# A change to a kernel

A Trainium2 kernel in raw Bass. Each change is traced through the code before it is run; then its result is given, and at the end why.

## The inputs

From the reference program:

~~~python
D_MODEL = 1024
BATCH = 1
SEQ = 1024
DEPTH = 2
DEC_BATCH = 8
DEC_SEQ = 1
PAST_LEN = 4096
PAGE_SIZE = 128
HEAD_DIM = 64
N_Q_HEADS = 8
N_KV_HEADS = 2
Q_PER_KV = N_Q_HEADS // N_KV_HEADS
ATTN_DIM = N_Q_HEADS * HEAD_DIM
KV_DIM = N_KV_HEADS * HEAD_DIM
CONV_GROUPS = 8
CONV_DIM = CONV_GROUPS * HEAD_DIM
MIX_DIM = ATTN_DIM + CONV_DIM
IN_DIM = ATTN_DIM + 2 * KV_DIM + 3 * CONV_DIM
WINDOW = 128
ATTN_BLOCK = 128
CONV_K = 3
ROPE_THETA = 10000.0
N_GROUPS = 4
EXPERTS_PER_GROUP = 8
N_EXPERTS = N_GROUPS * EXPERTS_PER_GROUP
TOP_K = 2
D_EXPERT = 512
MOE_BLOCK = 256
LN_EPS = 1e-5
DEEPNORM_ALPHA = (2 * DEPTH) ** 0.25
DEEPNORM_BETA = (8 * DEPTH) ** -0.25
kernel_name = 'hymba_swa_sinkconv_hmoe_step'
_drawn_inputs = setup_inputs
def setup_inputs(seed: int = 0) -> dict:
    key = jax.random.key(seed)
    ks = jax.random.split(key, 20)
    def nrm(k, shape, scale):
        return jax.random.normal(k, shape, jnp.float32) * scale
    buf = min(WINDOW, PAST_LEN)
    return {
        'x_prompt': nrm(ks[0], (BATCH, SEQ, D_MODEL), 1.0),
        'x_sample': nrm(ks[1], (DEC_BATCH, DEC_SEQ, D_MODEL), 1.0),
        'cache_k_win': nrm(ks[2], (DEPTH, DEC_BATCH, buf, N_KV_HEADS, HEAD_DIM), 1.0),
        'cache_v_win': nrm(ks[3], (DEPTH, DEC_BATCH, buf, N_KV_HEADS, HEAD_DIM), 1.0),
        'state_conv': nrm(ks[4], (DEPTH, DEC_BATCH, CONV_K - 1, CONV_DIM), 1.0),
        'w_in': nrm(ks[5], (DEPTH, D_MODEL, IN_DIM), D_MODEL ** -0.5),
        'w_o': nrm(ks[6], (DEPTH, MIX_DIM, D_MODEL), MIX_DIM ** -0.5 * DEEPNORM_BETA),
        'attn_sinks': nrm(ks[7], (DEPTH, N_Q_HEADS), 0.5),
        'conv_w': nrm(ks[8], (DEPTH, CONV_K, CONV_DIM), CONV_K ** -0.5),
        'ln1_g': 1.0 + nrm(ks[9], (DEPTH, D_MODEL), 0.02),
        'ln1_b': nrm(ks[10], (DEPTH, D_MODEL), 0.02),
        'w_router_group': nrm(ks[11], (DEPTH, D_MODEL, N_GROUPS), D_MODEL ** -0.5),
        'b_router_group': nrm(ks[12], (DEPTH, N_GROUPS), 0.01),
        'w_router_expert': nrm(ks[13], (DEPTH, D_MODEL, N_EXPERTS), D_MODEL ** -0.5),
        'b_router_expert': nrm(ks[14], (DEPTH, N_EXPERTS), 0.01),
        'w_gate': nrm(ks[15], (DEPTH, N_EXPERTS, D_MODEL, D_EXPERT), D_MODEL ** -0.5),
        'w_up': nrm(ks[16], (DEPTH, N_EXPERTS, D_MODEL, D_EXPERT), D_MODEL ** -0.5),
        'w_down': nrm(ks[17], (DEPTH, N_EXPERTS, D_EXPERT, D_MODEL), D_EXPERT ** -0.5 * DEEPNORM_BETA),
        'ln2_g': 1.0 + nrm(ks[18], (DEPTH, D_MODEL), 0.02),
        'ln2_b': nrm(ks[19], (DEPTH, D_MODEL), 0.02),
    }
def setup_inputs(seed=0):
    import zlib
    import numpy as np
    out = dict(_drawn_inputs(seed))
    spreads = {}
    factors = {'attn_sinks': 42.527, 'b_router_expert': 16.948, 'b_router_group': 8.0}
    for name, (base, spread) in spreads.items():
        noise = np.random.default_rng([zlib.crc32(name.encode()), seed]).standard_normal(out[name].shape)
        drawn = base * np.exp(spread * noise) if base else spread * noise
        out[name] = __import__('jax').numpy.asarray(drawn.astype(out[name].dtype))
    for name, factor in factors.items():
        out[name] = (out[name] * factor).astype(out[name].dtype)
    return out
~~~

## The kernel

This version passes the check below. Parts that the changes do not touch are left out, as marked.

~~~python
from contextlib import ExitStack, contextmanager
import numpy as np
import concourse.bass as bass
from concourse import mybir
F32 = mybir.dt.float32
I32 = mybir.dt.int32
ALU = mybir.AluOpType
ACT = mybir.ActivationFunctionType
AX = mybir.AxisListType
P = 128
DM = 1024
KD = DM // P
# ... lines 13 to 21 left out
NE = NG * NE_G
DE = 512
FD = DE // P
# ... lines 25 to 27 left out
CH = T // 3
NCH = 3
OVER = 22
FIRST = 2
# ... lines 32 to 44 stand in the diff
EPS2 = EPS / ALPHA ** 2
OVER_STEPS = 27
BIG = 1e30
BASE = 2
BY_POOL = ("xg_in0", "xg_in1", "sc_out0", "sc_out1", "ov_x", "ov_sc")
# ... lines 50 to 52 left out
def settle(eng, passed):
    eng.sem_inc(passed, 1)
# ... lines 55 to 77 left out
def build(nc, a):
    ctx = ExitStack()
    with ctx:
# ... lines 81 to 84 left out
        def ds(i, n):
            return bass.ds(i, n)
        ident = sb("ident", [P, P])
# ... lines 88 to 108 left out
        gates = sb("gates", [P, NBLK])
# ... lines 110 to 134 left out
        arena = sb("arena", [P, 40960])
# ... lines 136 to 189 left out
        before = ws(288, NT, NE)
# ... lines 191 to 199 left out
        gq = ws(1216, NE, parts=HALF)
# ... lines 201 to 206 left out
        wg = (at(8256, KD, DE), at(32336, KD, DE), at(0, KD, DE))
        wu = (at(12352, KD, DE), at(36432, KD, DE), at(4096, KD, DE))
        wd = (at(16448, FD, DM), at(20544, FD, DM))
        wg_half, wu_half = ([[w.rearrange("p k (f q j) -> p k q f j", q=2, j=2)[:, :, q] for q in range(2)] for w in ws3]
                            for ws3 in (wg, wu))
        xg = at(24656, 2, DM)
        xg_by_row = [xg[:, n].rearrange("t (p k) -> t k p", k=KD) for n in range(2)]
# ... lines 214 to 220 stand in the diff
        hidq = ws(1504, 256, parts=HALF)
        hidq_by_row = hidq.rearrange("t (f j) -> t j f", j=2)
# ... lines 223 to 227 left out
        ps = ctx.enter_context(nc.psum_tensor("ps", [P, 8, 512], F32))
        s = {n: sem(n) for n in (
            "const_in", "init", "copied", "ident_in", "xt_mm", "xt_a", "x2_ready", "x2_out", "l2_stat", "l2_rstd", "l2_sum", "l2_mean", "l2_square",
            *(f"l2_in{t}" for t in range(NT)), "w_in0", "w_in1", "w_in2", "proj_mm", "act_ev", "rot_used",
            "cos_done", "rope_done", "conv_done", "state_in", "state_set", "stage_done", "gate_staged", "v_t", "v_ev",
            "s_mm", "sm_ready", "p_ready", "p_norm", "pt_mm", "pt_ev", "pv_mm", "pv_half", "ot_half", "ot_ev", "wo_in",
            "wo_mm", "xr_in0", "xr_in1", "ln_stat", "ln_rstd", "ln_add", "x1_ready",
            "x1_out0", "x1_out1", "x1t_mm", "x1t_a", "x1t_d", "rt_mm", "lg_ev", "lnp_in", "smp_in",
            "smp_q", "smp_s", "smp_max", "smp_p", "smp_n", "smp_t", "smp_pt", "smp_o", "smp_sel", "smp_ot", "smp_mix",
            "small_out", "rk_m", "rk_c", "rk_r", "rk_inv", "idx_ready", "rk_total", "rk_count", "rk_perm", "rk_order",
# ... lines 238 to 244 stand in the diff
        N_CONST = 17
        block = ctx.enter_context(nc.Block())
        SIGNALS = {
# ... lines 248 to 251 left out
            "tensor": (
                "dn_mm", "gu_mm", "gq_mm", "ht_mm", "ov_dn", "ov_gu", "ov_xt", "ov_inv", "proj_mm", "rk_count", "rk_order", "rk_turned", "rk_ranked", "pt_mm", "pv_half", "pv_mm", "rk_c", "rk_inv",
# ... lines 254 to 260 stand in the diff
                "ln_stat", "p_norm", "ov_h", "ov_y", "rk_m", "rk_r", "rk_soft", "rope_done",
                "rot_used", "sm_ready", "smp_max", "smp_mix", "smp_p", "rk_total", "rk_perm", "rk_found", "rk_foundT",
                "order_ready", "ranked_ready", "rk_done", "ov_m", "ov_idx", "smp_pt", "smp_sel", "v_ev", "x1_ready", "x1t_d", "xg_d",
                "y_d"),
# ... lines 265 to 272 left out
        def _(sp):
# ... lines 274 to 304 left out
            for l in range(DEPTH):
# ... lines 306 to 330 left out
                def x1_out(b, slot, rows, pos):
                    sp.wait_ge(s["x1_ready"], BASE + NT * l + pos + 1)
                    settle(sp, s["sp_passed"])
                    for dst in (a["xs1"], a["ytok"][0]):
                        sp.dma_start(dst[ds(b * P, rows), :], x1[0:rows, slot]).then_inc(s[f"x1_out{slot}"], 16)
# ... lines 336 to 355 left out
                for i in range(3):
                    for slot in range(2):
# ... lines 358 to 364 stand in the diff
                    sp.dma_start(wu[slot], a["w_up"][l, e].rearrange("(p k) f -> p k f", p=P)
                                 ).then_inc(s[f"wu_in{slot}"], 16)
                def down_in(n, slot, e):
                    sp.wait_ge(s["dn_mm"], BASE + NE * l + n + 1)
                    settle(sp, s["sp_passed"])
                    sp.dma_start(wd[slot], a["w_down"][l, e].rearrange("(p k) f -> p k f", p=P)
                                 ).then_inc(s[f"wd_in{slot}"], 16)
# ... lines 372 to 390 left out
                sp.wait_ge(s["x1_out1"], BASE + 32 * 4 * (l + 1))
# ... lines 392 to 402 stand in the diff
                for slot in range(2):
                    sp.wait_ge(s[f"xg_in{slot}"], 16 * (NE // 2 * l + 1))
# ... lines 405 to 412 left out
                with sp.If(sp.value_load(over[0:1, OVER:OVER + 1], min_val=0, max_val=OVER) > 0):
                    sp.wait_ge(s["dn_mm"], BASE + NE * (l + 1) + 2)
# ... lines 415 to 428 left out
                sp.wait_ge(s["sc_out0"], 16 * (NE // 2) * (l + 1))
                sp.wait_ge(s["sc_out1"], 16 * (NE // 2) * (l + 1))
# ... lines 431 to 446 left out
        def _(pe):
            raise_to_base(pe, "tensor")
            mm = nc.tensor.matmul
# ... lines 450 to 456 stand in the diff
            settle(pe, s["pe_passed"])
            for l in range(DEPTH):
# ... lines 459 to 468 left out
                def first_project(c, ch, needs):
                    i = NCH * ch + c
                    pe.wait_ge(s[f"w_in{c}"], BASE + 16 * (6 * l + 1))
                    pe.wait_ge(s["act_ev"], BASE + NTILE * NCH * l + 6 + max(i - 2, 0))
# ... lines 473 to 711 left out
                mm(ps[:, 3, 96:96 + NE], ones[0:NE], dplace, start=True, stop=True).then_inc(s["rk_order"], 1)
                pe.wait_ge(s["rk_found"], BASE + l + 1)
                settle(pe, s["pe_passed"])
                tr(ps[0:64, 2, 128:256], found, ident[:]).then_inc(s["rk_turned"], 1)
                pe.wait_ge(s["rk_foundT"], BASE + l + 1)
                settle(pe, s["pe_passed"])
                mm(ps[:, 2, 256:320], foundT, perm, start=True, stop=True).then_inc(s["rk_ranked"], 1)
# ... lines 719 to 727 stand in the diff
                        settle(pe, s["pe_passed"])
                    for k in range(KD):
# ... lines 730 to 861 stand in the diff
                with pe.If(pe.value_load(over[0:1, OVER:OVER + 1], min_val=0, max_val=OVER) > 0):
                    pe.wait_ge(s["ov_m"], BASE + l + 1)
                    settle(pe, s["pe_passed"])
                    for i in range(2 * NT):
                        last = mm(ps[:, 0, 0:2 * OVER], over_slot[:, i], over_block[:, i].rearrange("p q n -> p (q n)"),
# ... lines 867 to 870 left out
                    pe.wait_ge(s["y_a"], BASE + NE * (l + 1))
                    pe.wait_ge(s["y_d"], BASE + NE * (l + 1))
                    settle(pe, s["pe_passed"])
                    with pe.Fori(0, OVER) as o:
# ... lines 875 to 879 left out
                        pe.wait_ge(s["ov_xa"], BASE + n + 1)
# ... lines 881 to 899 left out
        def _(act):
            raise_to_base(act, "scalar")
            act.sem_inc(s["xt_a"], 2)
            act.sem_inc(s["act_ev"], 6)
            for l in range(DEPTH):
# ... lines 905 to 979 left out
                def ot_evict(b, slot):
                    act.wait_ge(s["pv_mm"], BASE + NB * l + b + 1)
                    act.wait_ge(s["wo_mm"], BASE + NT * l + b + 2)
                    nc.scalar.copy(mixT[:, slot, 0:4].rearrange("p k t -> p (k t)"), ps[:, 5, :]
                                   ).then_inc(s["ot_ev"], 1)
                def weights_exp(part, tiles):
                    act.wait_ge(s["rk_soft"], BASE + 2 * l + part + 1)
                    nc.scalar.activation(g5[:, tiles], g5[:, tiles], ACT.Exp).then_inc(s["rk_exp"], 1)
# ... lines 988 to 1001 left out
                x1t_evict(7, P)
# ... lines 1003 to 1042 stand in the diff
                    if rows == MID:
                        for t in range(4):
                            last = nc.scalar.copy(ys[HALF:MID, slot, t * 256:(t + 1) * 256],
# ... lines 1046 to 1076 stand in the diff
                        act.wait_ge(s["ov_xt"], BASE + n + 1)
                        nc.scalar.copy(xgT[:, 0].rearrange("p k t -> p (k t)"),
                                       ps[:, 0:2, :].rearrange("p a b -> p (a b)")).then_inc(s["ov_xa"], 1)
                        act.wait_ge(s["ov_gu"], BASE + n + 1)
                        nc.scalar.activation(sg, ps[:, 2, :], ACT.Silu
                                             ).then_inc(s["ov_silu"], 1)
                with act.Else():
                    act.sem_inc(s["ov_xa"], OVER)
                    act.sem_inc(s["ov_silu"], OVER)
                def added2(t):
# ... lines 1087 to 1089 left out
                    act.wait_ge(s["l2_sum"], BASE + t - 1)
                    nc.scalar.activation(passed_over[r, 0], xin[t][r], ACT.Copy, accum_out=sums[r, t % 4, 0:1]
                                         ).then_inc(s["l2_sum"], 1)
                def mean2(t):
                    r = slice(0, P if t < NB else NS)
                    act.wait_ge(s["l2_sum"], BASE + t)
                    nc.scalar.mul(sums[r, t % 4, 1:2], sums[r, t % 4, 0:1], -1.0 / DM).then_inc(s["l2_mean"], 1)
                def squared2(t):
                    r = slice(0, P if t < NB else NS)
                    act.wait_ge(s["l2_mean"], BASE + t)
                    act.wait_ge(s["l2_square"], BASE + t - 1)
                    nc.scalar.activation(passed_over[r, 1], xin[t][r], ACT.Square, bias=sums[r, t % 4, 1:2],
                                         accum_out=sums[r, t % 4, 2:3]).then_inc(s["l2_square"], 1)
# ... lines 1103 to 1111 left out
        def _(dve):
# ... lines 1113 to 1150 left out
            for l in range(DEPTH):
                for i, (r, ch) in enumerate(ROTATED):
                    cols = slice(ch * CH, (ch + 1) * CH)
# ... lines 1154 to 1239 left out
                def residual(pos, slot, rows, turn):
# ... lines 1241 to 1245 left out
                    if rows < P:
                        for n in range(4):
                            cols = slice(n * 256, (n + 1) * 256)
# ... lines 1249 to 1360 left out
                def placed(tiles, part, bank):
# ... lines 1362 to 1364 left out
                    first, second = gate[:, 0, tiles], gate[:, 1, tiles]
# ... lines 1366 to 1426 left out
                step.mark(v.tensor_scalar(gates[:, FIRST:NE], ps[:, 2, 256 + NE + FIRST:256 + 2 * NE], 1.0 / ALPHA, None, ALU.mult))
                as_rows(slice(FIRST, NE), ps[:, 2, 256 + FIRST:256 + NE])
# ... lines 1429 to 1482 stand in the diff
                op(v.memset(past[:, 0:FIRST], 0.0))
# ... lines 1484 to 1497 left out
                op(v.tensor_copy(over[:], over_f[:]))
# ... lines 1499 to 1520 stand in the diff
                    settle(dve, s["dve_passed"])
                    home, base, cap, lo, low, hi, col = (ork[:, n] for n in range(7))
# ... lines 1523 to 1606 left out
        def _(pool):
# ... lines 1608 to 1612 left out
            for l in range(DEPTH):
                for i, (r, ch) in enumerate(ROTATED):
                    cols = slice(ch * CH, (ch + 1) * CH)
# ... lines 1616 to 1643 left out
                def stage_gate(pos, dst, b, cols):
# ... lines 1645 to 1647 left out
                    g.tensor_copy(dst, gT[:, :, ds(b * P, cols)]).then_inc(s["gate_staged"], 1)
# ... lines 1649 to 1672 left out
                inverse1(6, P)
# ... lines 1674 to 1697 stand in the diff
                                         in_=ys[0:rows, slot], in_offset=None, compute_op=ALU.add,
                                         bounds_check=T - 1, oob_is_err=False).then_inc(s[f"sc_out{slot}"], 16)
                pool.wait_ge(s["idx_ready"], BASE + l + 1)
                pool.wait_ge(s["x1_out0"], BASE + 32 * 5 * (l + 1))
# ... lines 1702 to 1737 stand in the diff
                    pool.wait_ge(s["xg_mm"], BASE + NE * (l + 1) + 2)
                    for slot in range(2):
                        pool.wait_ge(s[f"sc_out{slot}"], 16 * (NE // 2) * (l + 1))
# ... lines 1741 to 1744 left out
                    with pool.Fori(0, OVER) as o:
# ... lines 1746 to 1749 left out
                        g.tensor_copy(gcol[:, 0:1], gidx[:, ds(o + NE, 1)]).then_inc(s["ov_col"], 1)
                        g.tensor_copy(scol[:, 0:1], gidx[:, ds(o + NE, 1)]).then_inc(s["ov_col"], 1)
# ... lines 1752 to 1785 left out
def kernel(**inputs):
# ... lines 1787 to 1792 left out
    A, KV, C = NH * HD, NKV * HD, CG * P
    cols = [_np.arange(A, A + KV)]
# ... lines 1795 to 1797 left out
    at_b, at_c, at_h = A + 2 * KV, A + 2 * KV + C, A + 2 * KV + 2 * C
# ... lines 1799 to 1867 left out
~~~

## The check

Each version is built for the chip and then run in the instruction-level simulator with its race detector on. The run must end, and the outputs must be finite and agree with the reference within bounds. A version can fail by a data race, a semaphore race, a deadlock, NaN or inf, wrong values, a read of memory that it has not written, or a refusal by the build. The simulator fills memory that was never written with NaN and refuses most reads of bytes that still belong to an earlier tile. The race detector takes semaphore waits and drains, with what follows from them, as order. Queue order serves between TensorE's matmuls and transposes, except in the row-tile case below; on another engine it does not order a compute instruction's write after an earlier compute instruction's read, whatever the distance. It also counts as data races, when nothing orders them, two engines on one PSUM bank and 32-partition quadrant, reads included; two matmuls from different row tiles of one tiling mode into one bank and quadrant; and two Pool instructions in which different Q7 cores both read or both write the same 16 partitions, the cores being counted from each operand's start partition. A wait on an engine's compute instruction covers its earlier compute instructions. Most reads of SBUF or PSUM bytes last written under another tensor's name are refused, padding included.

## Change 1, to the kernel above

~~~diff
--- before.py
+++ after.py
@@ -32,13 +32,20 @@
 WIDE = 18
 NPAIR = NE - WIDE
 NMID = FIRST + NPAIR
-TAIL = NE - 6
 TURNS3 = ((NE + 2) // 3, (NE + 1) // 3, NE // 3)
 HALF = P // 2
 QUART = P // 4
 MID = HALF + QUART
 FULL = FIRST + 2
 EARLY_PAIRS = 6
+RANKED = FIRST + 2 * EARLY_PAIRS
+def kind(e):
+    if e < FIRST:
+        return MID, e, e + 1
+    if e in (RANKED, RANKED + 1):
+        return P, FIRST + e - RANKED, 0
+    pair = (e - FIRST) // 2 - (1 if e > RANKED else 0)
+    return (HALF, WIDE + pair, 0) if e % 2 else (MID, FULL + pair, FIRST + pair + 1)
 NBLK = NE + OVER
 ALPHA = (2 * DEPTH) ** 0.25
 EPS = 1e-5
@@ -214,7 +221,7 @@
         xgT = at(26704, 2, KD, P)
         sg = at(28752, FD * P)
         hid = at(29264, FD * P)
-        hid_by_row = hid.rearrange("t (q f j) -> t q j f", q=2, j=2)
+        hid_by_row = hid.rearrange("t (f k) -> t k f", k=FD)
         hT = at(29776, FD, P)
         ys = at(30288, 2, DM)
         sgq = ws(1248, 256, parts=HALF)
@@ -238,7 +245,7 @@
             "rk_found", "rk_turned", "rk_foundT", "rk_ranked", "order_ready", "ranked_ready", "rk_done",
             "ov_m", "ov_inv", "ov_idx",
             "wg_in0", "wg_in1", "wg_in2", "wu_in0", "wu_in1", "wu_in2", "wd_in0", "wd_in1", "xg_in0", "xg_in1", "xg_mm",
-            "xg_a", "xg_d", "gu_mm", "silu", "h_ready", "dn_mm", "y_a", "y_d", "sc_out0", "sc_out1", "gq_mm", "silu_q", "hq_ready", "y_q", "ht_mm", "ht_a", "ht_d",
+            "xg_a", "xg_d", "gu_mm", "silu", "h_ready", "dn_mm", "y_a", "y_d", "sc_out0", "sc_out1", "gq_mm", "silu_q", "hq_ready", "y_q", "ht_mm", "ht_d",
             "dve_step", "pool_step",
             "pe_passed", "dve_passed", "pool_passed", "sp_passed", "rk_exp", "rk_soft",
             "ys_free", "ov_xin", "ov_out", "ov_w", "ov_x", "ov_col", "ov_xt", "ov_xa", "ov_gu", "ov_silu", "ov_h", "ov_dn", "ov_y", "ov_sc")}
@@ -254,7 +261,7 @@
                 "rt_mm", "s_mm", "smp_o", "smp_ot", "smp_s", "smp_t", "v_t", "wo_mm", "x1t_mm", "xg_mm",
                 "xt_mm"),
             "scalar": (
-                "l2_sum", "l2_mean", "l2_square", "act_ev", "silu_q", "y_q", "ht_a", "ot_ev", "ot_half", "ov_silu", "ov_xa", "p_ready", "pt_ev", "rk_exp", "silu",
+                "l2_sum", "l2_mean", "l2_square", "act_ev", "silu_q", "y_q", "ot_ev", "ot_half", "ov_silu", "ov_xa", "p_ready", "pt_ev", "rk_exp", "silu",
                 "smp_n", "x1t_a", "xg_a", "xt_a", "y_a"),
             "vector": (
                 "conv_done", "h_ready", "hq_ready", "ht_d", "idx_ready", "init", "l2_stat", "x2_ready", "lg_ev", "ln_add",
@@ -358,7 +365,8 @@
                         res_in(2 * i + slot + 2, 1 - slot, P, 2 * i + slot + 3)
                         x1_out(2 * i + slot, 1 - slot, P, 2 * i + slot + 1)
                 def gate_up_in(n, slot, e):
-                    sp.wait_ge(s["gu_mm"], BASE + 2 * (NE * l + n) + 2)
+                    sp.wait_ge(s["gu_mm"], BASE + NE * l + n + 1)
+                    sp.wait_ge(s["xg_mm"], BASE + NE * l + n + 1)
                     settle(sp, s["sp_passed"])
                     sp.dma_start(wg[slot], a["w_gate"][l, e].rearrange("(p k) f -> p k f", p=P)
                                  ).then_inc(s[f"wg_in{slot}"], 16)
@@ -392,11 +400,7 @@
                 settle(sp, s["sp_passed"])
                 down_in(1, 1, 1)
                 def ranked_expert(n):
-                    pair = n // 2
-                    if pair == EARLY_PAIRS + 1:
-                        col = FIRST + n % 2
-                    else:
-                        col = (FULL, WIDE)[n % 2] + pair - (1 if pair <= EARLY_PAIRS else 2)
+                    col = kind(n)[1]
                     return sp.value_load(order[0:1, col:col + 1], min_val=0, max_val=NE - 1)
                 sp.wait_ge(s["order_ready"], BASE + l + 1)
                 settle(sp, s["sp_passed"])
@@ -450,7 +454,7 @@
             tr = nc.tensor.transpose
             pe.sem_inc(s["proj_mm"], 6)
             pe.sem_inc(s["wo_mm"], 2)
-            pe.sem_inc(s["gu_mm"], 6)
+            pe.sem_inc(s["gu_mm"], 3)
             pe.sem_inc(s["dn_mm"], 2)
             pe.sem_inc(s["xg_mm"], 2)
             pe.wait_ge(s["ident_in"], BASE + 16)
@@ -719,9 +723,9 @@
                 keep_busy(7)
                 pe.wait_ge(s["ranked_ready"], BASE + l + 1)
                 settle(pe, s["pe_passed"])
-                def gathered(e, slot, turn, rows):
-                    n = NE * l + e
-                    pe.wait_ge(s[f"xg_in{slot}"], 16 * (NE // 2 * l + turn + 1))
+                def gathered(e):
+                    rows, slot, n = kind(e)[0], e % 2, NE * l + e
+                    pe.wait_ge(s[f"xg_in{slot}"], 16 * (NE // 2 * l + e // 2 + 1))
                     pe.wait_ge(s["xg_a"], BASE + n)
                     pe.wait_ge(s["xg_d"], BASE + n)
                     if rows < P:
@@ -730,132 +734,89 @@
                         last = tr(ps[:, k // 4, (k % 4) * P:(k % 4) * P + rows], xg_by_row[slot][0:rows, k],
                                   ident[0:rows, 0:rows])
                     last.then_inc(s["xg_mm"], 1)
-                def gate_up(e, slot, slot3, turn3, rows, m):
-                    def quarter():
-                        pe.wait_ge(s["ht_d"], BASE + n)
-                        pe.wait_ge(s["y_q"], BASE + NMID * l + m - 1)
+                def gate_up(e):
+                    rows, _, m = kind(e)
+                    slot, slot3, n = e % 2, e % 3, NE * l + e
+                    turn3 = TURNS3[slot3] * l + e // 3 + 1
+                    pe.wait_ge(s["xg_a"], BASE + n + 1)
+                    pe.wait_ge(s["xg_d"], BASE + n + 1)
+                    pe.wait_ge(s[f"wg_in{slot3}"], BASE + 16 * turn3)
+                    pe.wait_ge(s["h_ready"], BASE + n)
+                    if rows == P:
+                        pe.wait_ge(s["hq_ready"], BASE + NMID * l + FIRST + EARLY_PAIRS)
+                        for w, bank, done in ((wg, 2, "wg_in"), (wu, 3, "wu_in")):
+                            pe.wait_ge(s[f"{done}{slot3}"], BASE + 16 * turn3)
+                            for k in range(KD):
+                                last = mm(ps[:, bank, :], xgT[:, slot, k], w[slot3][:, k],
+                                          start=(k == 0), stop=(k == KD - 1))
+                        last.then_inc(s["gu_mm"], 1)
+                        return
+                    pe.wait_ge(s[f"wu_in{slot3}"], BASE + 16 * turn3)
+                    for k in range(KD):
+                        mm(ps[HALF:P, 2, :], xgT[:, slot, k, 0:HALF], wg[slot3][:, k],
+                           start=(k == 0), stop=(k == KD - 1))
+                        last = mm(ps[0:HALF, 2, :], xgT[:, slot, k, 0:HALF], wu[slot3][:, k],
+                                  start=(k == 0), stop=(k == KD - 1))
+                    last.then_inc(s["gu_mm"], 1)
+                    if rows == MID:
                         pe.wait_ge(s["hq_ready"], BASE + NMID * l + m - 1)
                         for k in range(KD):
                             for t, (w, q) in enumerate(((wu_half, 0), (wu_half, 1), (wg_half, 0), (wg_half, 1))):
-                                last = mm(ps[QUART * t:QUART * (t + 1), 5, 0:256], xgT[:, slot, k, HALF:MID],
+                                last = mm(ps[QUART * t:QUART * (t + 1), 3, 0:256], xgT[:, slot, k, HALF:MID],
                                           w[slot3][q][:, k], start=(k == 0), stop=(k == KD - 1))
                         last.then_inc(s["gq_mm"], 1)
+                def hidden_turned(e):
+                    rows, _, m = kind(e)
                     n = NE * l + e
-                    pe.wait_ge(s["xg_a"], BASE + n + 1)
-                    pe.wait_ge(s["xg_d"], BASE + n + 1)
-                    pe.wait_ge(s[f"wg_in{slot3}"], BASE + 16 * (TURNS3[slot3] * l + turn3 + 1))
-                    pe.wait_ge(s[f"wu_in{slot3}"], BASE + 16 * (TURNS3[slot3] * l + turn3 + 1))
-                    if rows == MID and e <= TAIL:
-                        quarter()
-                    pe.wait_ge(s["h_ready"], BASE + 2 * n)
-                    for q in range(2):
-                        if rows == P:
-                            for w, at_c in ((wg_half, 0), (wu_half, 256)):
-                                for k in range(KD):
-                                    last = mm(ps[:, 2 + q, at_c:at_c + 256], xgT[:, slot, k], w[slot3][q][:, k],
-                                              start=(k == 0), stop=(k == KD - 1))
-                        else:
-                            for k in range(KD):
-                                mm(ps[HALF:P, 2 + q, 0:256], xgT[:, slot, k, 0:HALF], wg_half[slot3][q][:, k],
-                                   start=(k == 0), stop=(k == KD - 1))
-                                last = mm(ps[0:HALF, 2 + q, 0:256], xgT[:, slot, k, 0:HALF], wu_half[slot3][q][:, k],
-                                          start=(k == 0), stop=(k == KD - 1))
-                        last.then_inc(s["gu_mm"], 1)
-                    if rows == MID and e > TAIL:
-                        quarter()
-                def hidden_turned(e, q, rows, m):
-                    n = NE * l + e
-                    pe.wait_ge(s["ht_a" if q == 0 else "ht_d"], BASE + n)
-                    if rows == MID and q == 0:
+                    live = P if rows == P else HALF
+                    pe.wait_ge(s["ht_d"], BASE + n)
+                    pe.wait_ge(s["h_ready"], BASE + n + 1)
+                    if rows < P:
+                        settle(pe, s["pe_passed"])
+                    for f in range(FD):
+                        last = tr(ps[:, 4, f * live:(f + 1) * live], hid_by_row[0:live, f], ident[0:live, 0:live])
+                    if rows == MID:
                         pe.wait_ge(s["hq_ready"], BASE + NMID * l + m)
                         settle(pe, s["pe_passed"])
                         for f in range(2):
-                            tr(ps[:, 4, 256 + f * HALF:256 + (f + 1) * HALF], hidq_by_row[:, f],
-                               ident[0:HALF, 0:HALF])
-                    if q == 1:
-                        pe.wait_ge(s["y_q"], BASE + NMID * l + (m - 1 if rows == MID else m))
-                    pe.wait_ge(s["h_ready"], BASE + 2 * n + q + 1)
-                    live = min(rows, HALF) if rows < P else P
-                    if rows < P:
-                        settle(pe, s["pe_passed"])
-                    for f in range(2 * q, 2 * q + 2):
-                        last = tr(ps[:, 4 + q, (f % 2) * P:(f % 2) * P + live], hid_by_row[0:live, q, f % 2],
-                                  ident[0:live, 0:live])
+                            last = tr(ps[:, 4, 256 + f * HALF:256 + (f + 1) * HALF], hidq_by_row[:, f],
+                                      ident[0:HALF, 0:HALF])
                     last.then_inc(s["ht_mm"], 1)
-                def down(e, slot, turn, rows):
-                    n = NE * l + e
-                    pe.wait_ge(s["ht_a"], BASE + n + 1)
-                    pe.wait_ge(s[f"wd_in{slot}"], BASE + 16 * (NE // 2 * l + turn + 1))
+                def down(e):
+                    rows, _, m = kind(e)
+                    slot, n = e % 2, NE * l + e
+                    pe.wait_ge(s["ht_d"], BASE + n + 1)
+                    pe.wait_ge(s[f"wd_in{slot}"], BASE + 16 * (NE // 2 * l + e // 2 + 1))
                     pe.wait_ge(s["y_a"], BASE + n)
                     pe.wait_ge(s["y_d"], BASE + n)
                     if rows == P:
                         for h in range(2):
                             for f in range(FD):
-                                if h == 0 and f == 2:
-                                    pe.wait_ge(s["ht_d"], BASE + n + 1)
                                 last = mm(ps[:, 6 + h, :], hT[:, f], wd[slot][:, f, h * 512:(h + 1) * 512],
                                           start=(f == 0), stop=(f == FD - 1))
                     else:
                         for f in range(FD):
-                            if f == 2:
-                                pe.wait_ge(s["ht_d"], BASE + n + 1)
                             mm(ps[0:HALF, 6, :], hT[:, f, 0:HALF], wd[slot][:, f, 0:512],
                                start=(f == 0), stop=(f == FD - 1))
                             last = mm(ps[HALF:P, 7, :], hT[:, f, 0:HALF], wd[slot][:, f, 512:DM],
                                       start=(f == 0), stop=(f == FD - 1))
                         if rows == MID:
+                            pe.wait_ge(s["y_q"], BASE + NMID * l + m - 1)
                             for f in range(FD):
                                 for t in range(4):
                                     last = mm(ps[QUART * t:QUART * (t + 1), 5, 0:256], hT[:, f, HALF:MID],
                                               wd[slot][:, f, t * 256:(t + 1) * 256],
                                               start=(f == 0), stop=(f == FD - 1))
                     last.then_inc(s["dn_mm"], 1)
-                def pair(e, turn, slot3, turn3, m, first, second, then):
-                    gate_up(e, 0, slot3[0], turn3[0], first, m)
-                    hidden_turned(e, 0, first, m)
-                    gathered(e + 1, 1, turn, second)
-                    hidden_turned(e, 1, first, m)
-                    down(e, 0, turn, first)
-                    if second == MID:
-                        m += 1
-                    gate_up(e + 1, 1, slot3[1], turn3[1], second, m)
-                    hidden_turned(e + 1, 0, second, m)
-                    if then:
-                        gathered(e + 2, 0, turn + 1, then)
-                    hidden_turned(e + 1, 1, second, m)
-                    down(e + 1, 1, turn, second)
-                gathered(0, 0, 0, MID)
-                def at_slots(e):
-                    return (e % 3, (e + 1) % 3), (e // 3, (e + 1) // 3)
-                def three_pairs(i, e0, m0):
-                    for j in range(0, 6, 2):
-                        slot3, turn3 = at_slots(e0 + j)
-                        pair(6 * i + e0 + j, 3 * i + (e0 + j) // 2, slot3, (2 * i + turn3[0], 2 * i + turn3[1]),
-                             3 * i + m0 + j // 2, MID, HALF, P)
-                pair(0, 0, *at_slots(0), 1, MID, MID, MID)
-                settle(pe, s["pe_passed"])
-                for i in range(2):
-                    three_pairs(i, 2, FIRST + 1)
-                pair(14, 7, *at_slots(14), FIRST + EARLY_PAIRS, P, P, P)
-                settle(pe, s["pe_passed"])
-                for e in range(16, TAIL, 2):
-                    pair(e, e // 2, *at_slots(e), e // 2 + 1, MID, HALF, P)
-                def products_in(e):
-                    gate_up(e, e % 2, e % 3, e // 3, (MID, HALF)[e % 2], e // 2 + 1)
+                gathered(0)
+                for e in range(NE):
+                    gate_up(e)
                     if e < NE - 1:
-                        gathered(e + 1, (e + 1) % 2, (e + 1) // 2, (HALF, MID)[e % 2])
-                def products_out(e):
-                    down(e, e % 2, e // 2, (MID, HALF)[e % 2])
-                def turned(e):
-                    hidden_turned(e, 0, (MID, HALF)[e % 2], e // 2 + 1)
-                    hidden_turned(e, 1, (MID, HALF)[e % 2], e // 2 + 1)
-                products_in(TAIL)
-                turned(TAIL)
-                for e in range(TAIL + 1, NE):
-                    products_in(e)
-                    products_out(e - 1)
-                    turned(e)
-                products_out(NE - 1)
+                        gathered(e + 1)
+                    if e > 0:
+                        down(e - 1)
+                    hidden_turned(e)
+                down(NE - 1)
                 settle(pe, s["pe_passed"])
                 pe.wait_ge(s["rk_done"], BASE + l + 1)
                 settle(pe, s["pe_passed"])
@@ -1003,40 +964,25 @@
                 weights_exp(0, slice(0, EARLY))
                 x1t_evict(8, P)
                 weights_exp(1, slice(EARLY, NT))
-                def xg_evict(e, slot, rows):
-                    n = NE * l + e
+                def xg_evict(e):
+                    rows, slot, n = kind(e)[0], e % 2, NE * l + e
                     act.wait_ge(s["xg_mm"], BASE + n + 3)
-                    act.wait_ge(s["gu_mm"], BASE + 2 * n + 4)
+                    act.wait_ge(s["gu_mm"], BASE + n + 2)
                     nc.scalar.copy(xgT[:, slot, 0:4, 0:rows], ps[:, 0, :].rearrange("p (k t) -> p k t", k=4)[:, :, 0:rows]
                                    ).then_inc(s["xg_a"], 1)
-                def silu(e, rows, turn=None):
-                    n = NE * l + e
-                    def quarter():
-                        act.wait_ge(s["gq_mm"], BASE + NMID * l + turn)
-                        act.wait_ge(s["hq_ready"], BASE + NMID * l + turn - 1)
-                        nc.scalar.activation(sgq, ps[HALF:P, 5, 0:256], ACT.Silu).then_inc(s["silu_q"], 1)
-                    if rows == MID and e <= TAIL:
-                        quarter()
-                    live = P if rows == P else HALF
-                    for q in range(2):
-                        act.wait_ge(s["gu_mm"], BASE + 2 * n + q + 1 + 6)
-                        act.wait_ge(s["h_ready"], BASE + 2 * n + q - 1)
-                        src = ps[:, 2 + q, 0:256] if rows == P else ps[HALF:P, 2 + q, 0:256]
-                        nc.scalar.activation(sg[0:live, q * 256:(q + 1) * 256], src, ACT.Silu).then_inc(s["silu"], 1)
-                    if rows == MID and e > TAIL:
-                        quarter()
-                def ht_evict(e, rows):
+                def silu(e):
+                    rows, _, m = kind(e)
                     n = NE * l + e
                     live = P if rows == P else HALF
-                    act.wait_ge(s["ht_mm"], BASE + 2 * n + 1)
-                    last = nc.scalar.copy(hT[:, 0:2, 0:live],
-                                          ps[:, 4, 0:256].rearrange("p (f t) -> p f t", f=2)[:, :, 0:live])
+                    act.wait_ge(s["gu_mm"], BASE + n + 1 + 3)
+                    act.wait_ge(s["h_ready"], BASE + n)
+                    nc.scalar.activation(sg[0:live], ps[P - live:P, 2, :], ACT.Silu).then_inc(s["silu"], 1)
                     if rows == MID:
-                        last = nc.scalar.copy(hT.rearrange("p (q f) t -> p f q t", q=2)[:, :, :, HALF:MID],
-                                              ps[:, 4, 256:384].rearrange("p (f q t) -> p f q t", f=2, q=2))
-                    last.then_inc(s["ht_a"], 1)
-                def y_evict(e, slot, rows):
-                    n = NE * l + e
+                        act.wait_ge(s["gq_mm"], BASE + NMID * l + m)
+                        act.wait_ge(s["hq_ready"], BASE + NMID * l + m - 1)
+                        nc.scalar.activation(sgq, ps[HALF:P, 3, 0:256], ACT.Silu).then_inc(s["silu_q"], 1)
+                def y_evict(e):
+                    rows, slot, n = kind(e)[0], e % 2, NE * l + e
                     live = P if rows == P else HALF
                     act.wait_ge(s["dn_mm"], BASE + n + 3)
                     act.wait_ge(s["ys_free"], BASE + n + 1)
@@ -1046,31 +992,14 @@
                                                   ps[QUART * t:QUART * (t + 1), 5, 0:256])
                         last.then_inc(s["y_q"], 1)
                     nc.scalar.copy(ys[0:live, slot, 0:512], ps[0:live, 6, :]).then_inc(s["y_a"], 1)
-                def pair(e, turn, first, second, then):
-                    silu(e, first, turn)
-                    ht_evict(e, first)
-                    xg_evict(e + 1, 1, second)
-                    y_evict(e, 0, first)
-                    silu(e + 1, second, turn + 1)
-                    ht_evict(e + 1, second)
-                    if then:
-                        xg_evict(e + 2, 0, then)
-                    y_evict(e + 1, 1, second)
-                xg_evict(0, 0, MID)
-                pair(0, 1, MID, MID, MID)
-                for i in range(EARLY_PAIRS):
-                    pair(2 * i + 2, FIRST + i + 1, MID, HALF, P)
-                pair(2 * EARLY_PAIRS + 2, 0, P, P, P)
-                for e in range(2 * EARLY_PAIRS + 4, TAIL, 2):
-                    pair(e, e // 2 + 1, MID, HALF, P)
-                for e in range(TAIL, NE):
-                    silu(e, (MID, HALF)[e % 2], e // 2 + 1)
+                xg_evict(0)
+                for e in range(NE):
+                    silu(e)
                     if e < NE - 1:
-                        xg_evict(e + 1, (e + 1) % 2, (HALF, MID)[e % 2])
-                    if e > TAIL:
-                        y_evict(e - 1, (e - 1) % 2, (HALF, MID)[e % 2])
-                    ht_evict(e, (MID, HALF)[e % 2])
-                y_evict(NE - 1, 1, HALF)
+                        xg_evict(e + 1)
+                    if e > 0:
+                        y_evict(e - 1)
+                y_evict(NE - 1)
                 with act.If(act.value_load(over[0:1, OVER:OVER + 1], min_val=0, max_val=OVER) > 0):
                     with act.Fori(0, OVER) as o:
                         n = OVER * l + o
@@ -1429,54 +1358,41 @@
                 for q in range(2):
                     step.link(v.tensor_copy(gq[QUART * q:QUART * (q + 1)], gates[HALF:MID, 0:NE]))
                 dve.sem_inc(s["ranked_ready"], 1)
-                def xg_evict(e, slot, rows):
-                    n = NE * l + e
+                def xg_evict(e):
+                    rows, slot, n = kind(e)[0], e % 2, NE * l + e
                     dve.wait_ge(s["xg_mm"], BASE + n + 3)
-                    dve.wait_ge(s["gu_mm"], BASE + 2 * n + 4)
+                    dve.wait_ge(s["gu_mm"], BASE + n + 2)
                     v.tensor_copy(xgT[:, slot, 4:8, 0:rows], ps[:, 1, :].rearrange("p (k t) -> p k t", k=4)[:, :, 0:rows]
                                   ).then_inc(s["xg_d"], 1)
-                def hidden(e, col, rows, turn=None):
-                    n = NE * l + e
-                    def quarter():
-                        dve.wait_ge(s["silu_q"], BASE + NMID * l + turn)
-                        dve.wait_ge(s["ht_mm"], BASE + 2 * n)
-                        v.scalar_tensor_tensor(hidq, ps[0:HALF, 5, 0:256], gq[:, ds(col, 1)], sgq,
-                                               ALU.mult, ALU.mult).then_inc(s["hq_ready"], 1)
-                    if rows == MID and e <= TAIL:
-                        quarter()
-                    live = P if rows == P else HALF
-                    for q in range(2):
-                        dve.wait_ge(s["silu"], BASE + 2 * n + q + 1)
-                        dve.wait_ge(s["ht_mm"], BASE + 2 * n + q - 1)
-                        up = ps[:, 2 + q, 256:512] if rows == P else ps[0:HALF, 2 + q, 0:256]
-                        cols = slice(q * 256, (q + 1) * 256)
-                        v.scalar_tensor_tensor(hid[0:live, cols], up, gates[0:live, ds(col, 1)], sg[0:live, cols],
-                                               ALU.mult, ALU.mult).then_inc(s["h_ready"], 1)
-                    if rows == MID and e > TAIL:
-                        quarter()
-                def ht_evict(e, rows):
+                def hidden(e):
+                    rows, col, m = kind(e)
                     n = NE * l + e
                     live = P if rows == P else HALF
-                    dve.wait_ge(s["ht_mm"], BASE + 2 * n + 2)
-                    v.tensor_copy(hT[:, 2:4, 0:live], ps[:, 5, 0:256].rearrange("p (f t) -> p f t", f=2)[:, :, 0:live]
-                                  ).then_inc(s["ht_d"], 1)
-                def y_evict(e, slot, rows):
-                    n = NE * l + e
+                    dve.wait_ge(s["silu"], BASE + n + 1)
+                    dve.wait_ge(s["ht_mm"], BASE + n)
+                    up = ps[:, 3, :] if rows == P else ps[0:HALF, 2, :]
+                    v.scalar_tensor_tensor(hid[0:live], up, gates[0:live, ds(col, 1)], sg[0:live],
+                                           ALU.mult, ALU.mult).then_inc(s["h_ready"], 1)
+                    if rows == MID:
+                        dve.wait_ge(s["silu_q"], BASE + NMID * l + m)
+                        v.scalar_tensor_tensor(hidq, ps[0:HALF, 3, 0:256], gq[:, ds(col, 1)], sgq,
+                                               ALU.mult, ALU.mult).then_inc(s["hq_ready"], 1)
+                def ht_evict(e):
+                    rows, n = kind(e)[0], NE * l + e
+                    live = P if rows == P else HALF
+                    dve.wait_ge(s["ht_mm"], BASE + n + 1)
+                    last = v.tensor_copy(hT[:, :, 0:live], ps[:, 4, 0:4 * live].rearrange("p (f t) -> p f t", f=4))
+                    if rows == MID:
+                        last = v.tensor_copy(hT.rearrange("p (q f) t -> p f q t", q=2)[:, :, :, HALF:MID],
+                                             ps[:, 4, 256:384].rearrange("p (f q t) -> p f q t", f=2, q=2))
+                    last.then_inc(s["ht_d"], 1)
+                def y_evict(e):
+                    rows, slot, n = kind(e)[0], e % 2, NE * l + e
                     live = P if rows == P else HALF
                     dve.wait_ge(s["dn_mm"], BASE + n + 3)
                     dve.wait_ge(s["ys_free"], BASE + n + 1)
                     v.tensor_copy(ys[0:live, slot, 512:DM], ps[P - live:P, 7, :]).then_inc(s["y_d"], 1)
-                def pair(e, cols, turn, first, second, then):
-                    hidden(e, cols[0], first, turn)
-                    ht_evict(e, first)
-                    xg_evict(e + 1, 1, second)
-                    y_evict(e, 0, first)
-                    hidden(e + 1, cols[1], second, turn + 1)
-                    ht_evict(e + 1, second)
-                    if then:
-                        xg_evict(e + 2, 0, then)
-                    y_evict(e + 1, 1, second)
-                xg_evict(0, 0, MID)
+                xg_evict(0)
                 spill, past = ovs[:, 2], ovs[:, 3]
                 ts(spill, places, WIDE - 0.5, float(QUART), ALU.is_lt, ALU.mult)
                 ts(past, places, FULL - 0.5, float(QUART), ALU.is_lt, ALU.mult)
@@ -1499,22 +1415,14 @@
                 op(v.scalar_tensor_tensor(over_f[:, OVER + 2:OVER + 3], over_f[:, OVER:OVER + 1], 1.0,
                                           over_f[:, OVER + 2:OVER + 3], ALU.min, ALU.add))
                 dve.sem_inc(s["rk_done"], 1)
-                pair(0, (0, 1), 1, MID, MID, MID)
-                settle(dve, s["dve_passed"])
-                for i in range(EARLY_PAIRS):
-                    pair(2 * i + 2, (i + FULL, i + WIDE), FIRST + i + 1, MID, HALF, P)
-                pair(2 * EARLY_PAIRS + 2, (FIRST, FIRST + 1), 0, P, P, P)
-                settle(dve, s["dve_passed"])
-                for e in range(2 * EARLY_PAIRS + 4, TAIL, 2):
-                    pair(e, (e // 2 + FULL - FIRST, e // 2 + WIDE - FIRST), e // 2 + 1, MID, HALF, P)
-                for e in range(TAIL, NE):
-                    hidden(e, e // 2 + (FULL, WIDE)[e % 2] - FIRST, (MID, HALF)[e % 2], e // 2 + 1)
+                for e in range(NE):
+                    hidden(e)
                     if e < NE - 1:
-                        xg_evict(e + 1, (e + 1) % 2, (HALF, MID)[e % 2])
-                    if e > TAIL:
-                        y_evict(e - 1, (e - 1) % 2, (HALF, MID)[e % 2])
-                    ht_evict(e, (MID, HALF)[e % 2])
-                y_evict(NE - 1, 1, HALF)
+                        xg_evict(e + 1)
+                    if e > 0:
+                        y_evict(e - 1)
+                    ht_evict(e)
+                y_evict(NE - 1)
                 settle(dve, s["dve_passed"])
                 with dve.If(dve.value_load(over[0:1, OVER:OVER + 1], min_val=0, max_val=OVER) > 0):
                     dve.wait_ge(s["dn_mm"], BASE + NE * (l + 1) + 2)
@@ -1674,24 +1582,26 @@
                 stage_gate(8, mixT[:, 1, 4:8, :], 7, P)
                 inverse1(7, P)
                 inverse1(8, P)
-                def gather(e, slot, col, rows):
-                    n = NE * l + e
+                def gather(e):
+                    rows, col, _ = kind(e)
+                    slot, n = e % 2, NE * l + e
                     pool.wait_ge(s["xg_mm"], BASE + n + 1)
                     settle(pool, s["pool_passed"])
                     g.indirect_dma_start(out=xg[0:rows, slot], out_offset=None, in_=a["xs1"],
                                          in_offset=bass.IndirectOffsetOnAxis(ap=gidx[0:rows, col:col + 1], axis=0),
                                          bounds_check=T - 1, oob_is_err=False).then_inc(s[f"xg_in{slot}"], 16)
-                def scatter(e, slot, turn, col, rows, turn_other):
-                    n = NE * l + e
-                    if turn is not None:
-                        pool.wait_ge(s[f"sc_out{slot}"], 16 * (NE // 2 * l + turn))
+                def scatter(e):
+                    rows, col, _ = kind(e)
+                    slot, n = e % 2, NE * l + e
+                    if e > 1:
+                        pool.wait_ge(s[f"sc_out{slot}"], 16 * (NE // 2 * l + e // 2))
                         settle(pool, s["pool_passed"])
                     pool.sem_inc(s["ys_free"], 1)
                     pool.wait_ge(s["y_a"], BASE + n + 1)
                     pool.wait_ge(s["y_d"], BASE + n + 1)
                     settle(pool, s["pool_passed"])
-                    if turn_other is not None:
-                        pool.wait_ge(s[f"sc_out{1 - slot}"], 16 * (NE // 2 * l + turn_other))
+                    if e > 0:
+                        pool.wait_ge(s[f"sc_out{1 - slot}"], 16 * (NE // 2 * l + (e + 1) // 2))
                         settle(pool, s["pool_passed"])
                     g.indirect_dma_start(out=a["ytok"][0],
                                          out_offset=bass.IndirectOffsetOnAxis(ap=gidx[0:rows, col:col + 1], axis=0),
@@ -1702,36 +1612,14 @@
                 pool.wait_ge(s["x1_out1"], BASE + 32 * 4 * (l + 1))
                 pool.wait_ge(s["smp_mix"], BASE + l + 1)
                 pool.wait_ge(s["wo_mm"], BASE + NT * (l + 1) + 2)
-                gather(0, 0, 0, MID)
-                gather(1, 1, 1, MID)
+                gather(0)
+                gather(1)
                 pool.wait_ge(s["ranked_ready"], BASE + l + 1)
-                gather(2, 0, FULL, MID)
-                scatter(0, 0, None, 0, MID, None)
-                gather(3, 1, WIDE, HALF)
-                scatter(1, 1, None, 1, MID, 1)
-                def pair_rows(p, mid, narrow, then, live, then_live):
-                    gather(2 * p + 2, 0, then[0], then_live[0])
-                    scatter(2 * p, 0, p, mid, live[0], p)
-                    gather(2 * p + 3, 1, then[1], then_live[1])
-                    scatter(2 * p + 1, 1, p, narrow, live[1], p + 1)
-                some, full = (MID, HALF), (P, P)
-                for i in range(EARLY_PAIRS - 1):
-                    pair_rows(i + 1, i + FULL, i + WIDE, (i + FULL + 1, i + WIDE + 1), some, some)
-                p = EARLY_PAIRS
-                pair_rows(p, FULL + p - 1, WIDE + p - 1, (FIRST, FIRST + 1), some, full)
-                pair_rows(p + 1, FIRST, FIRST + 1, (FULL + p, WIDE + p), full, some)
-                def gathered_at(e):
-                    gather(e, e % 2, e // 2 + (FULL, WIDE)[e % 2] - FIRST, (MID, HALF)[e % 2])
-                def scattered_at(e):
-                    scatter(e, e % 2, e // 2, e // 2 + (FULL, WIDE)[e % 2] - FIRST, (MID, HALF)[e % 2], (e + 1) // 2)
-                for e in range(2 * EARLY_PAIRS + 4, NE):
-                    if e < TAIL - 1:
-                        gathered_at(e + 2)
-                    elif e < NE - 3:
-                        if e == TAIL - 1:
-                            gathered_at(e + 2)
-                        gathered_at(e + 3)
-                    scattered_at(e)
+                gather(2)
+                for e in range(NE):
+                    if e < NE - 3:
+                        gather(e + 3)
+                    scatter(e)
                 pool.wait_ge(s["rk_done"], BASE + l + 1)
                 settle(pool, s["pool_passed"])
                 with pool.If(pool.value_load(over[0:1, OVER:OVER + 1], min_val=0, max_val=OVER) > 0):
~~~

### Trace

1. Hunks in order.
- Constants: `TAIL` goes; `RANKED` = 14 and `kind(e)` come, giving rows, column and MID turn.
- `hid_by_row` becomes "t (f k) -> t k f".
- `ht_a` leaves the semaphore list and SIGNALS.
- SP: `gate_up_in` waits on halved `gu_mm` plus `xg_mm`; `ranked_expert` uses `kind`.
- PE: initial `gu_mm` is 3. Gate/up goes to banks 2 and 3 at width 512, the quarter products to bank 3, transposes all to bank 4, the down quarter stays in bank 5. Down is delayed by one expert.
- ACT: one silu per expert, no hT eviction.
- DVE: one `hidden`, all of `ht_evict`, and y eviction before ht eviction.
- Pool: gathers run three ahead.

2. `kind` by hand. e=0,1 give MID, columns 0,1, m=1,2. e=2: MID, 4, m=3. e=3: HALF, 18. e=12: MID, 9, m=8. e=13: HALF, 23. e=14,15: P, columns 2,3. e=16: pair 7-1=6, MID, 10, m=9. e=30: pair 13, column 17, m=16=NMID. e=31: HALF, 31. The old `ranked_expert` gave n=14 -> 2 and n=16 -> 4+8-2=10, so the columns agree.

3. Hidden layout. `wd` is loaded "(p k) f", so hT[p,k] needs hidden unit 4p+k. Full-width `w[slot3][:, k]` leaves hid columns in natural order, and `hid_by_row[:, f]` picks columns f, f+4, and so on: unit 4p+f. The quarter keeps its halves: unit 4p+2q+j. Its transposes put (j, q, t) at 256:384, and `hT.rearrange("p (q f) t -> p f q t", q=2)` sends that to k=2q+j. For P the eviction reads 4*128=512 columns, for HALF 256; bank 4 holds both, and the MID quarter at 256:384 is disjoint from 0:256.

4. Does the weight refill pass too early? Old: BASE+6+2k >= BASE+2n+2 gives k >= n-2. New: BASE+3+k >= BASE+n+1 gives the same k. But the quarter matmuls come after the `gu_mm` increment and still read the weights. The added `xg_mm` wait needs BASE+2+g >= BASE+n+1, so `gathered(n-2)` is done, and PE issues that after `gate_up(n-3)` with its quarter. Matmuls complete in program order by the Trainium skill's TensorE page, so slot n%3 is free. In layer 1, n=0 and n=1 need 31 and 32 gathers in total, all from layer 0.

5. The same question for xgT. `xg_evict(e)` needs BASE+n+2, meaning the half part of `gate_up(e-2)`; its quarter may be running. The preceding `xg_mm` wait BASE+n+3 needs `gathered(e)`, issued after `gate_up(e-1)`. That covers the quarter on both ACT and DVE.

6. Bank 2. `gate_up(e)` waits `h_ready` BASE+n, hence `hidden(e-1)` is over, which itself waited for silu(e-1). ACT reads partitions 64-127 and DVE reads 0-63 afterwards. Interleaved accumulation groups lie in different quadrants (0-63 against 64-127), so neither start clears the other's bits.

7. Bank 3. MID writes wait `hq_ready` m-1, so the last quarter read is over. At e=14 the wait is on 2+6=8, which is m of e=12. At e=15 `h_ready` covers `hidden(14)` reading `ps[:, 3, :]`. At e=16 (m=9) `hq_ready` 8 is old, but `h_ready` BASE+16 covers `hidden(15)`. The four 32-row outputs use separate quadrants. ACT reads 64-127, signals `silu_q`, then DVE reads 0-63. No pair is left unordered.

8. Bank 4 and hT. `hidden_turned(e)` waits `ht_d` BASE+n: the previous eviction. hid and hidq transposes in one MID expert both have K=64 from partition 0, one row tile. `ht_evict(e)` overwrites hT, which `down(e-1)` reads; its `ht_mm` wait is met by transposes issued after `down(e-1)`, and `y_evict(e-1)` waited `dn_mm` before it too. The one increment on the second copy covers both copies.

9. Bank 5 and ys. The down quarter waits `y_q` m-1; `y_a` BASE+n also follows the earlier `y_q`. Bank 6 is read by ACT, bank 7 by DVE, each after `dn_mm` BASE+n+3 (2 initial plus n+1). For e=14 no quarter is written.

10. SBUF writes after reads. sg: `silu(e)` waits `h_ready` BASE+n. sgq: `hq_ready` m-1. hid and hidq: `hidden(e)` waits `ht_mm` BASE+n, whose increment follows the hidq transposes for MID. The first reads of gates and gq come on DVE after its own step waits on their writes, ahead of `ranked_ready`.

11. Is there a cycle on PE? Trip e=1: `gate_up(1)` needs `xg_a` for 1 and `h_ready` for 0; ACT does silu(0), `xg_evict(1)`. `gathered(2)` needs the gather of 2, issued before any scatter. `down(0)` needs `ht_d` 1, from DVE trip 0. `hidden_turned(1)` needs `hidden(1)`, which needs silu(1): ACT is free, since trip 0 has no y eviction. Trip 15: `down(14)` needs y of 13, evicted in trip 14 after `down(13)`. Last: `down(31)` after `hidden_turned(31)`, and both evictors end with y of 31.

12. Pool. The order is now gather(3), scatter(0). gather(e+3) needs `gathered(e+1)`, behind `gate_up(e)`, `down(e-2)` and `y_evict(e-3)`; `ys_free` for e-3 was given by an earlier scatter. scatter(e) needs `down(e)`, behind `gathered(e+2)`, whose gather went out one trip earlier. Counts: e=2 waits 1 on its slot and 1 on the other; e=31 waits 15 and 16, as many as were issued. The last gather is 28+3=31.

13. SP. `down_in(n)` needs `down(n-2)`, now behind `gate_up(n-1)`. The loop's lines are left out; if weights are issued in expert order this is satisfiable. `gate_up_in(2)` needs `gathered(0)`, which depends on x1 stores waited for earlier on SP.

14. Settles. Those before partial-row transposes remain, including the one after `hq_ready`. The removed ones after pairs 0 and 14 follow no wait of their own. The overflow path's transposes are left out; its silu reads the whole of bank 2 into `sg`, not the old halves, so dependence on the old form is improbable. Left-out users of `gu_mm`, `h_ready` or `ht_a` cannot be seen.

15. Weighing. No printed line gives a fault. The riskiest access is the bank 3 quarter product reading weights and xgT after `gu_mm` has fired; `sp.wait_ge(s["xg_mm"], BASE + NE * l + n + 1)` closes it for weights, and the evictors' `xg_mm` wait for xgT. The residue is in unseen SP and overflow lines. The version is expected to pass.

Verdict before the run: it passes the check (chance of passing: 85 in 100).

### Result

The version passed the check. It also gave the right result on a Trainium2 chip.

## Why change 1 passed

A near version failed with a data race:

~~~text
RaceCondition: Single-core race (core 0)
WRITE(arena) without proper synchronization with prior op READ(arena) which is PE instruction #1123, but this WRITE is only synchronized with PE instructions through #1122. The current op is SDMA packets on HWDGE queue of SP (qSPDynamicHW) engines 0,1,2,3,4,5,6,7,8,9,10,11,12,13,14,15 (#95 on engine 0).
Prior Instruction I-4286 :  PE Matmult wait:S[wu_in0]>=18 out=[dt.float32@ps_set+263168:[[4096, 64], [1, 512]]] in=[dt.float32@arena_set+8256:[[40960, 128], [1, 512]], dt.float32@arena_set+26704:[[40960, 128], [1, 64]]] start_tensor_calc=True stop_tensor_calc=False tile_size=(128, 64) tile_position=(0, 64) 
[cut]
~~~

From that version to this one (the hunks that bear on the fault; 5 others are left out):

~~~diff
--- before.py
+++ after.py
@@ -366,6 +366,6 @@
                         x1_out(2 * i + slot, 1 - slot, P, 2 * i + slot + 1)
                 def gate_up_in(n, slot, e):
-                    sp.wait_ge(s["gu_mm"], BASE + NE * l + n)
-                    sp.wait_ge(s["xg_mm"], BASE + NE * l + n)
+                    sp.wait_ge(s["gu_mm"], BASE + NE * l + n + 1)
+                    sp.wait_ge(s["xg_mm"], BASE + NE * l + n + 1)
                     settle(sp, s["sp_passed"])
                     sp.dma_start(wg[slot], a["w_gate"][l, e].rearrange("(p k) f -> p k f", p=P)
@@ -984,13 +982,4 @@
                         act.wait_ge(s["hq_ready"], BASE + NMID * l + m - 1)
                         nc.scalar.activation(sgq, ps[HALF:P, 3, 0:256], ACT.Silu).then_inc(s["silu_q"], 1)
-                def ht_evict(e):
-                    rows, n = kind(e)[0], NE * l + e
-                    live = P if rows == P else HALF
-                    act.wait_ge(s["ht_mm"], BASE + n + 1)
-                    last = nc.scalar.copy(hT[:, 0:2, 0:live], ps[:, 4, 0:2 * live].rearrange("p (f t) -> p f t", f=2))
-                    if rows == MID:
-                        last = nc.scalar.copy(hT.rearrange("p (q f) t -> p f q t", q=2)[:, :, :, HALF:MID],
-                                              ps[:, 4, 256:384].rearrange("p (f q t) -> p f q t", f=2, q=2))
-                    last.then_inc(s["ht_a"], 1)
                 def y_evict(e):
                     rows, slot, n = kind(e)[0], e % 2, NE * l + e
@@ -1394,6 +1382,9 @@
                     live = P if rows == P else HALF
                     dve.wait_ge(s["ht_mm"], BASE + n + 1)
-                    v.tensor_copy(hT[:, 2:4, 0:live], ps[:, 4, 2 * live:4 * live].rearrange("p (f t) -> p f t", f=2)
-                                  ).then_inc(s["ht_d"], 1)
+                    last = v.tensor_copy(hT[:, :, 0:live], ps[:, 4, 0:4 * live].rearrange("p (f t) -> p f t", f=4))
+                    if rows == MID:
+                        last = v.tensor_copy(hT.rearrange("p (q f) t -> p f q t", q=2)[:, :, :, HALF:MID],
+                                             ps[:, 4, 256:384].rearrange("p (f q t) -> p f q t", f=2, q=2))
+                    last.then_inc(s["ht_d"], 1)
                 def y_evict(e):
                     rows, slot, n = kind(e)[0], e % 2, NE * l + e
~~~

The change is most exposed where SP refills a weight buffer that PE still reads. In `gate_up_in`, `gu_mm` starts 3 above BASE and rises once per expert, so `BASE + NE * l + n + 1` demands n-2 finished experts, the last being n-3, the previous user of that third. Quarter products come after that increment. `BASE + NE * l + n + 1` on `xg_mm` demands `gathered(n-2)`, which PE issues after them; the skill has matmuls complete in program order.

The near version waited for one less on both. Likely at n=3, `gu_mm >= BASE + 3` held from the initial increments and `xg_mm` asked only for `gathered(0)`. The message's read fits expert 0's first gate product: `wait:S[wu_in0]>=18` is BASE+16, 8256 is `wg[0]`, 26704 is `xgT` slot 0, position (0, 64) is `ps[HALF:P, 2, :]`. The write is an SP DMA ordered only through PE #1122. With n+1, n=3 needs `gate_up(0)` and `gathered(1)`.

The near version also let ACT and DVE read bank 4 together after `ht_mm`. By the skill's bank rule, reads included, that is likely a second race, not shown by its run; here DVE alone copies bank 4.

The deciding rule, no write before the reads finish, comes from the message; the counts come from the code.

The trace in hindsight. The forecast was right. Step 4 decided it, and its counts for one layer recount correctly, as do those of steps 5 to 9 and 12. Its conclusion "so slot n%3 is free" does not follow from these waits at the layer edge. For the first expert of layer 1 the count is 32, and 32%3 is 2, while `TURNS3` and `e % 3` give that expert slot 0, last read by expert 30. The wait demands only 30 finished experts, through 29. It is covered by SP's earlier waits, among them those for `sc_out0` and `sc_out1` at `16 * (NE // 2) * (l + 1)`, after all of layer 0's down products. Steps 13 and 14 rested on left-out SP and overflow lines; the pass settles the SP doubt, but not whether the overflow branch ran.

To carry over. When increments per expert are halved and a buffer rotates in three, recompute the initial count and each refill wait at the first refill and at the layer edge, and cover reads issued after the counted increment.
